# A change to a kernel

A Trainium2 kernel in raw Bass. Each change is traced through the code before it is run; then its result is given, and at the end why.

## The inputs

From the reference program:

~~~python
D_MODEL = 1024
BATCH = 1
SEQ = 512
DEPTH = 2
CTX_LEN = 256
GRID_W = 64
HEAD_DIM = 64
N_HEADS_A = (D_MODEL // 2) // HEAD_DIM
N_KV_A = N_HEADS_A // 4
GQA_GROUP = N_HEADS_A // N_KV_A
WINDOW = 128
BLOCK = 128
BAND = BLOCK + 2 * WINDOW
CONV_CH = D_MODEL // 4
CONV_W = 3
DIFF_DIM = 32
N_HEADS_C = (D_MODEL // 4) // (2 * DIFF_DIM)
N_EXPERTS = 16
EXPERT_FF = D_MODEL
CAPACITY_FACTOR = 2
ROPE_THETA = 10000.0
EPS = 1e-6
NEG_INF = -1e30
A_Q = N_HEADS_A * HEAD_DIM
A_KV = N_KV_A * HEAD_DIM
C_QK = N_HEADS_C * 2 * DIFF_DIM
C_V = N_HEADS_C * 2 * DIFF_DIM
PROJ_SPLITS = (A_Q, A_KV, A_KV, CONV_CH, CONV_CH, CONV_CH, C_QK, C_QK, C_V)
PROJ_DIM = A_Q + 2 * A_KV + 3 * CONV_CH + 2 * C_QK + C_V
MIX_DIM = A_Q + CONV_CH + C_V
kernel_name = 'hybrid_parallel_heads_ec_moe_dit'
_drawn_inputs = setup_inputs
def setup_inputs(seed: int = 0) -> dict:
    key = jax.random.key(seed)
    ks = jax.random.split(key, 20)
    D = D_MODEL
    f32 = jnp.float32
    def nrm(k, shape, s):
        return jax.random.normal(k, shape, f32) * s
    return {
        'x': nrm(ks[0], (BATCH, SEQ, D), 1.0),
        'c': nrm(ks[1], (BATCH, D), 1.0),
        'ctx': nrm(ks[2], (BATCH, CTX_LEN, D), 1.0),
        'c_ctx': nrm(ks[3], (D,), 1.0),
        'w_ada': nrm(ks[4], (DEPTH, D, 6 * D), 0.5 * D ** -0.5),
        'b_ada': nrm(ks[5], (DEPTH, 6 * D), 0.02),
        'norm1': 1.0 + nrm(ks[6], (DEPTH, D), 0.02),
        'norm2': 1.0 + nrm(ks[7], (DEPTH, D), 0.02),
        'w_in': nrm(ks[8], (DEPTH, D, PROJ_DIM), D ** -0.5),
        'w_out': nrm(ks[9], (DEPTH, MIX_DIM, D), MIX_DIM ** -0.5),
        'attn_sink': nrm(ks[10], (DEPTH, N_HEADS_A), 0.5),
        'conv_w': nrm(ks[11], (DEPTH, CONV_W, CONV_CH), CONV_W ** -0.5),
        'diff_lambda': nrm(ks[12], (DEPTH, 4, DIFF_DIM), 0.1),
        'diff_subln': 1.0 + nrm(ks[13], (DEPTH, 2 * DIFF_DIM), 0.02),
        'router': nrm(ks[14], (DEPTH, D, N_EXPERTS), D ** -0.5),
        'w_gate': nrm(ks[15], (DEPTH, N_EXPERTS, D, EXPERT_FF), D ** -0.5),
        'w_up': nrm(ks[16], (DEPTH, N_EXPERTS, D, EXPERT_FF), D ** -0.5),
        'w_down': nrm(ks[17], (DEPTH, N_EXPERTS, EXPERT_FF, D), EXPERT_FF ** -0.5),
        'norm_final': 1.0 + nrm(ks[18], (D,), 0.02),
    }
def setup_inputs(seed=0):
    import zlib
    import numpy as np
    out = dict(_drawn_inputs(seed))
    spreads = {}
    factors = {'norm1': 5.367,
     'norm2': 6.235,
     'attn_sink': 8.0,
     'diff_subln': 190.915,
     'norm_final': 23.819,
     'diff_lambda': 2.739}
    for name, (base, spread) in spreads.items():
        noise = np.random.default_rng([zlib.crc32(name.encode()), seed]).standard_normal(out[name].shape)
        drawn = base * np.exp(spread * noise) if base else spread * noise
        out[name] = __import__('jax').numpy.asarray(drawn.astype(out[name].dtype))
    for name, factor in factors.items():
        out[name] = (out[name] * factor).astype(out[name].dtype)
    return out
~~~

## The kernel

This version passes the check below. Parts that the changes do not touch are left out, as marked.

~~~python
import math
from contextlib import ExitStack
import numpy as np
import concourse.bass as bass
from concourse import mybir
F32 = mybir.dt.float32
F32R = mybir.dt.float32r
BF16 = mybir.dt.bfloat16
U32 = mybir.dt.uint32
ALU = mybir.AluOpType
ACT = mybir.ActivationFunctionType
AX_X = mybir.AxisListType.X
P = 128
# ... lines 14 to 19 left out
HEAD = 64
DIFF = 32
CAPACITY_FACTOR = 2
CONV_W = 3
SMALL_LOADS = 10
def rope_tables(seq):
# ... lines 26 to 37 left out
    tab = np.concatenate(parts, 1)
    return np.ascontiguousarray(tab.reshape(seq // P, P, -1).transpose(1, 0, 2))
def by_partition(w, rows, cols=None):
# ... lines 41 to 46 left out
def build_program(nc, x, c, ctx, c_ctx, w_ada, b_ada, norm1, norm2, w_in, w_out, attn_sink, conv_w,
                  diff_lambda, diff_subln, router, w_gate, w_up, w_down, norm_final, rope, out):
    DEPTH, D = norm1.shape
    PROJ = 256 * w_in.shape[1]
    SEQ, CTX = x.shape[1], ctx.shape[1]
    NX, NC = SEQ // P, CTX // P
    NB = NX + NC
    T = NB * P
    KD = D // P
    NE = router.shape[2]
    F = w_gate.shape[5]
    KF = F // P
    CAPX, CAPC = CAPACITY_FACTOR * SEQ // NE, CAPACITY_FACTOR * CTX // NE
    CAP = CAPX + CAPC
# ... lines 61 to 69 left out
    def sb(name, shape, dt=F32):
        return es.enter_context(nc.sbuf_tensor(name, shape, dt))
    def sem(name):
        return es.enter_context(nc.semaphore(name))
# ... lines 74 to 77 left out
    arena = sb("arena", [P, 25360])
    BIG = 7680
# ... lines 80 to 107 left out
    n_x = [area(BIG + 8448 + D * n, D) for n in range(3)]
    n_n = [area(BIG + 8448 + 3072 + D * n, D) for n in range(2)]
    n_j = area(BIG + 8448 + 5120, D)
    o_x = [area(BIG + D * n, D) for n in range(3)]
    o_n = [area(BIG + 3072 + D * n, D) for n in range(2)]
    o_h = [area(BIG + 5120 + D * n, 8, P) for n in range(2)]
    g1row = [area(BIG + 7168, D), area(BIG + 8192, D)]
    o_t = area(BIG + 9216, D)
    xg = area(BIG + 10240, D)
    sg = area(BIG + 12032, F)
    hrow = area(BIG + 13056, F)
    yg = area(BIG + 14080, D)
    work = area(BIG + 16128, SEQ)
    g2row = area(BIG + 16640, D)
    sqd = kd
    xs = [area(BIG + 5120 + 8 * CAP * n, 8, CAP) for n in range(2)]
    hTs = area(BIG + 5120 + 16 * CAP, 6, P)
    ident = sb("ident", [P, P])
    identb = sb("identb", [P, P], BF16)
# ... lines 127 to 133 stand in the diff
    pack = sb("pack", [P, 62])
    bcol = sb("bcol", [P, DEPTH, 48])
    cs = sb("cs", [P, KD, 32])
    modrow = sb("modrow", [P, 512])
    modsum = sb("modsum", [P, 4, 2])
    mod = sb("mod", [P, DEPTH, 48, 2])
    acol = sb("acol", [P, DEPTH, 2, KD, 2])
    sinkb = sb("sinkb", [P, DEPTH, HW])
    lamr = arena[:, 2 * P:2 * P + DEPTH * 4 * DIFF]
    lamp = sb("lamp", [P, DEPTH, 2, DIFF])
    lam2 = sb("lam2", [P, DEPTH, 2])
    nlam = sb("nlam", [P, DEPTH])
    sublc = sb("sublc", [P, DEPTH])
    stat = sb("stat", [P, 3, NB])
    smx = sb("smx", [P, 3, 8])
# ... lines 149 to 160 stand in the diff
    gcur = sb("gcur", [P, 2])
    gidx = sb("gidx", [CAP, 1], U32)
    sidx = sb("sidx", [P, 2], U32)
    perch = sb("perch", [1, 5, 2])
    psum = es.enter_context(nc.psum_tensor("psum", [P, 4096], F32))
    def bank(b, n=512, off=0):
        return psum[:, b * 512 + off:b * 512 + off + n]
# ... lines 168 to 195 left out
    free = sem("ring_free")
    landed = [sem(f"ring_landed{s}") for s in range(RING)]
    def slot(n, k):
        return ring[:, n % RING, :].rearrange("p (k m) -> p k m", k=k)
    def arrive(e, n):
        e.wait_ge(landed[n % RING], 16 * (n // RING + 1))
# ... lines 202 to 211 left out
    dch = sem("dve_chain")
# ... lines 213 to 222 left out
    def dlink(e, ins):
        chains["d"] += 1
        ins.then_inc(dch, 1)
        e.wait_ge(dch, chains["d"])
    def alink(e, ins):
        chains["a"] += 1
        ins.then_inc(ach, 1)
        e.wait_ge(ach, chains["a"])
    def plink(e, ins):
        chains["p"] += 1
        ins.then_inc(pch, 1)
        e.wait_ge(pch, chains["p"])
    def nq(l):
        return NB if l < DEPTH - 1 else NX
# ... lines 237 to 285 left out
    def signals(l):
        n = nq(l)
        s = dict.fromkeys("xn rt nt hd ha kvc ta ke vdc tb kde".split(), NB)
        s |= dict.fromkeys("pa pb".split(), NB - 1)
        s |= dict.fromkeys("rope ropeb".split(), NX)
        s |= dict.fromkeys("qe qde x1 ort orc oxn ot od oa lg".split(), n)
        s |= dict.fromkeys("S nm exp".split(), 16 * n)
        s |= dict.fromkeys("rc scaled T c4".split(), 8 * n)
        s |= dict.fromkeys("rl first".split(), 4 * n)
        s |= dict.fromkeys("AV mix".split(), 6 * n)
        s |= dict(dnorm=2 * n)
        s |= dict(cm=6 if l < DEPTH - 1 else 3, cx=3, ce=conv_results(l, 99))
# ... lines 298 to 304 stand in the diff
        s |= {f"{name}{j}": 16 * len(range(j, n, 3)) for j in range(3) for name in ("ox", "stx")}
        s |= {f"stn{j}": 16 * len(range(j, n, 2)) for j in range(2)}
        return s
    SIGNALS = [signals(l) for l in range(DEPTH)]
    stage_sem = {name: sem(name) for name in SIGNALS[0]}
    class Layer:
        def __init__(self, l):
            self.base = {name: sum(SIGNALS[j][name] for j in range(l)) for name in stage_sem}
        def __getitem__(self, name):
            return stage_sem[name]
        def __call__(self, name, value):
            return stage_sem[name], value + self.base[name]
    LS = [Layer(l) for l in range(DEPTH)]
    def mixc(k):
        return convo[:, k - 4, :] if k in (4, 5) else hT[:, k, :]
    def toks(b):
        return slice(b * P, (b + 1) * P)
    def stream(b):
        return 0 if b < NX else 1
# ... lines 324 to 338 left out
    def done_o(l, t):
        return LS[l]("po", t + 1) if t < nq(l) - 1 else (free, where[("wout", l)] + 4)
# ... lines 341 to 358 left out
    def _(sp):
        def load(n):
            if n >= RING:
                sp.wait_ge(free, n - RING + 1)
            src, k = units[n]
            sp.dma_start(slot(n, k), src).then_inc(landed[n % RING], 16)
        n = 0
        sp.wait_ge(s_cload, 16 * SMALL_LOADS)
        for l in range(DEPTH):
            base = where[("exp", l)]
            while n < base:
# ... lines 370 to 372 left out
                if n == where[("wout", 0)]:
                    for m, (src, k) in enumerate(ada_stream):
                        if m < ADA_SLOTS:
                            sp.wait_ge(free, ADA_SLOT + m + 1)
                        else:
                            sp.wait_ge(ada_free, m - ADA_SLOTS + 1)
                        sp.dma_start(slot(ADA_SLOT + m % ADA_SLOTS, k), src).then_inc(ada_landed[m % ADA_SLOTS], 16)
# ... lines 380 to 383 left out
            def load_matrix(which, expert, e, m0):
                for q in range(4):
                    m = base + m0 + q
                    sp.wait_ge(free, unit_no(l, e, m0 + q) + (1 - RING))
                    src = wv[which][expert, q] if isinstance(expert, int) else wv[which][bass.ds(expert, 1), q]
                    sp.dma_start(slot(m, 2), src).then_inc(landed[m % RING], 16)
# ... lines 390 to 398 left out
            n = base + UNITS_E * NE
    @block.gpsimd
    def _(pool):
        pool.memset(ident[:], 0.0)
        pool.memset(identb[:], 0.0)
        pool.memset(masks[:], 0.0)
        pool.memset(sel[:], 0.0)
# ... lines 406 to 414 stand in the diff
                               pattern=[[-1, P]], channel_multiplier=1)
        pool.affine_select(out=masks[:, 0, :], in_=masks[:, 0, :], compare_op=ALU.is_ge, fill=MASKED, base=0,
                           pattern=[[1, P]], channel_multiplier=-1)
        pool.affine_select(out=masks[:, 1, :], in_=masks[:, 1, :], compare_op=ALU.is_ge, fill=MASKED, base=0,
# ... lines 419 to 425 stand in the diff
            def rows(b):
                if l == 0:
                    return x[0, toks(b), :] if b < NX else ctx[0, (b - NX) * P:(b - NX + 1) * P, :]
                return res[toks(b), :]
            if l:
                pool.wait_ge(*LS[l - 1]("sc", 16 * NE))
                pool.wait_ge(*LS[l - 1]("sk", 16 * NE))
            pool.dma_start(ropet, rope).then_inc(L["tab"], 16)
            for t in range(NB):
                if t >= 3:
                    pool.wait_ge(*L("xn", t - 2))
                pool.dma_start(n_x[t % 3], rows(t)).then_inc(L[f"nx{t % 3}"], 16)
            for st in ATT[l]:
                if st.kind == "D":
# ... lines 440 to 442 left out
                    pool.tensor_scalar(p0, p0, smx[:, 2, u % 8:u % 8 + 1], None, ALU.mult).then_inc(L["first"], 1)
            tq = nq(l) * P
            pool.wait_ge(*L("mix", 2 * nq(l)))
            pool.tensor_tensor(sqd[:, :, 0:tq], dout[:, :, 0:tq], dout[:, :, 0:tq], ALU.mult).then_inc(L["dsq"], 1)
            pool.wait_ge(*L("AV", 6 * nq(l)))
            for t in range(3):
                pool.dma_start(o_x[t % 3], rows(t)).then_inc(L[f"ox{t % 3}"], 16)
            for t in range(nq(l)):
                pool.wait_ge(*L("x1", t + 1))
                pool.dma_start(res[toks(t), :], o_x[t % 3]).then_inc(L[f"stx{t % 3}"], 16)
                pool.wait_ge(*L("oxn", t + 1))
                pool.dma_start(xnd[toks(t), :], o_n[t % 2]).then_inc(L[f"stn{t % 2}"], 16)
                if t + 3 < nq(l):
                    pool.wait_ge(*L(f"stx{t % 3}", 16 * (t // 3 + 1)))
                    pool.dma_start(o_x[t % 3], rows(t + 3)).then_inc(L[f"ox{t % 3}"], 16)
            for j in range(3):
                pool.wait_ge(*L(f"stx{j}", 16 * len(range(j, nq(l), 3))))
            for j in range(2):
                pool.wait_ge(*L(f"stn{j}", 16 * len(range(j, nq(l), 2))))
            n_tok = CAP if l < DEPTH - 1 else CAPX
            pool.wait_ge(*L("ri", 1))
# ... lines 464 to 490 left out
            with pool.Fori(0, NE - 2) as e:
                pool.wait_ge(*L("gat", e * 16 + 32))
                pool.wait_ge(*L("xt", e + 2))
                pool.tensor_copy(gidx[0:n_tok, :], iT[0:n_tok, bass.ds(e + 2, 1)]).then_inc(L["gi"], 1)
# ... lines 495 to 498 left out
                pool.tensor_copy(sidx[:, 0:1], jT[:, 0, bass.ds(e, 1)]).then_inc(L["gi"], 1)
                if both:
                    pool.tensor_copy(sidx[:, 1:2], jT[:, 1, bass.ds(e, 1)]).then_inc(L["gi"], 1)
# ... lines 502 to 520 left out
        pool.dma_start(g1row[0], norm_final.rearrange("(a n) -> a n", a=1).broadcast_to([P, D])).then_inc(s_nf, 16)
        for t in range(3):
            pool.dma_start(o_x[t], res[toks(t), :]).then_inc(f_in[t % 3], 16)
        for t in range(NX):
            pool.wait_ge(f_out, t + 1)
            pool.dma_start(out[0, toks(t), :], o_x[t % 3]).then_inc(s_end, 16)
            if t + 3 < NX:
                pool.wait_ge(s_end, 16 * (t + 1))
                pool.dma_start(o_x[t % 3], res[toks(t + 3), :]).then_inc(f_in[t % 3], 16)
        pool.wait_ge(s_end, 16 * NX)
    @block.scalar
    def _(act):
# ... lines 533 to 545 left out
        for l in range(DEPTH):
            act.dma_start(rout[:, l], router[l].rearrange("(k p) e -> p k e", p=P)).then_inc(s_rout, 16)
# ... lines 548 to 554 left out
        for l in range(DEPTH):
# ... lines 556 to 563 left out
            for i in range(NB + 2):
                if i < NB:
# ... lines 566 to 568 left out
                    for k in range(4, 8):
                        ins = act.activation(hT[:, k, toks(t)], bank(1, P, (k - 4) * P), ACT.Identity,
                                             bias=mod[:, l, k, s:s + 1], scale=acol[:, l, 0, k, s:s + 1])
# ... lines 572 to 574 left out
                if 1 <= i <= NB:
# ... lines 576 to 590 left out
                    act.activation(v_sb[:, t, :], bank(kb, P, P), ACT.Copy).then_inc(L["kvc"], 1)
                if i >= 2:
                    t = i - 2
                    if t < nq(l):
                        act.wait_ge(*L("ta", t + 1))
                        act.activation(qT[:, :, toks(t)], bank(6).rearrange("p (a m) -> p a m", a=4), ACT.Copy,
                                       scale=HEAD ** -0.5).then_inc(L["qe"], 1)
            for i in range(NB + 1):
# ... lines 599 to 608 left out
                if i >= 1 and i - 1 < nq(l):
                    t = i - 1
                    act.wait_ge(*L("tb", t + 1))
                    act.activation(qdT[:, :, toks(t)], bank(6, 256).rearrange("p (a m) -> p a m", a=2), ACT.Copy,
                                   scale=DIFF ** -0.5).then_inc(L["qde"], 1)
            act.wait_ge(*L("ropeb", NX))
            act.wait_ge(*L("tb", NB))
            steps = ATT[l]
            def exponent(st, x):
# ... lines 618 to 622 left out
                act.activation(prob[u % NPROB][:, 0:st.width], psum[:, s0:s0 + st.width], ACT.Exp,
                               bias=smx[:, 0, u % 8:u % 8 + 1], accum_out=smx[:, 1, u % 8:u % 8 + 1]
                               ).then_inc(L["exp"], 1)
            for i in range(len(steps) + 2):
                j, part = conv_piece(l, i - 1)
                if part in ("high", "ctx") and j < 2:
                    act.wait_ge(*conv_done(l, j, part))
                    at, n = (1, SEQ) if part == "high" else (PADX + 1, CTX)
                    act.activation(upad[:, j, at:at + n], bank(6, n), ACT.Copy).then_inc(L["ce"], 1)
# ... lines 632 to 634 left out
                if i >= 2:
# ... lines 636 to 638 left out
                        act.wait_ge(*L("AV", reader_before(l, st.i)))
                    for x, buf in enumerate(st.pt):
                        at, n = turned_at(st, x), len(st.blocks)
                        ins = act.activation(PT[buf][:, 0:n, :],
                                             psum[:, at:at + n * P].rearrange("p (a m) -> p a m", a=n), ACT.Copy)
                    ins.then_inc(L["c4"], 1)
                    if i >= 4 and sums_here(l, steps[i - 4]):
# ... lines 646 to 676 stand in the diff
                act.activation(sg[:, 0:n_col], psum[:, 1024:1024 + n_col], ACT.Silu).then_inc(L["silu"], 1)
            for e, _ in body_experts(act):
                silu(e, unit_no(l, e, UP) if isinstance(e, int) and e == 0
                     else unit_no(l, e, GATE + 4 - UNITS_E))
            silu(NE - 1, unit_no(l, NE - 1, GATE + 4 - UNITS_E))
        for t in range(NX):
            act.wait_ge(f_in[t % 3], 16 * (t // 3 + 1))
            alink(act, act.activation(o_n[t % 2], o_x[t % 3], ACT.Square, accum_out=stat[:, 0, t:t + 1]))
            act.activation(stat[:, 1, t:t + 1], stat[:, 0, t:t + 1], ACT.Sqrt, bias=eps[:], scale=1.0 / D
                           ).then_inc(f_rms, 1)
    @block.tensor
    def _(pe):
        mm, tr = pe.matmul, pe.transpose
        pe.wait_ge(s_const, 1)
        pe.wait_ge(s_cload, 16 * SMALL_LOADS)
        tr(bank(0, 62), packr, ident[0:62, 0:62])
        tr(bank(1, 96), packb, ident[0:96, 0:96]).then_inc(s_pack, 1)
        pe.wait_ge(s_cs, 1)
        def ada_mm(gi, at=0):
# ... lines 696 to 698 left out
            for h in range(2):
# ... lines 700 to 709 left out
                ins.then_inc(free if gi < 4 else ada_free, 1)
# ... lines 711 to 720 left out
        for l in range(DEPTH):
            L = LS[l]
            last = l == DEPTH - 1
            for i in range(NB + 2):
# ... lines 725 to 735 left out
                if 1 <= i <= NB:
# ... lines 737 to 739 left out
                    if t >= 2:
                        pe.wait_ge(*L("kvc", t - 1))
                        pe.wait_ge(*L("rope", min(t - 1, NX)))
                    for j in range(3):
# ... lines 744 to 751 left out
                        if t == (NX if last and j < 2 else NB) - 1:
                            ins.then_inc(free, 1)
                        elif j == 2:
                            ins.then_inc(L["pa"], 1)
                if i >= 2:
# ... lines 757 to 768 left out
                    tr(bank(7, P, P), rk[t % 2][:, P:2 * P], ident[:]).then_inc(L["ta"], 1)
            for i in range(NB + 1):
                if i < NB:
# ... lines 772 to 774 left out
                    else:
                        pe.wait_ge(*L("vdc", t - 1))
                        pe.wait_ge(*L("ropeb", min(t - 1, NX)))
                    for j in range(3):
# ... lines 779 to 790 left out
                        if t == (NX if last and j < 1 else NB) - 1:
                            ins.then_inc(free, 1)
# ... lines 793 to 816 left out
            def scores(st):
# ... lines 818 to 829 left out
                for at, n, k0 in pieces:
                    for x in range(2):
                        s0 = scores_at(st, x) + at
                        if st.kind == "D":
                            g = 2 * st.n + x
                            rows, c = slice(32 * (g % 4), 32 * (g % 4) + 32), g // 4
                            q, key = qdT[rows, c, toks(st.b)], kd[rows, c, k0:k0 + n]
                        else:
                            rows = slice(64 * x, 64 * x + 64)
# ... lines 839 to 854 left out
            def beside(i):
                j, part = conv_piece(l, i)
                if part:
# ... lines 858 to 862 left out
                    t0, n, ks = dict(low=(0, SEQ, range(4)), high=(0, SEQ, range(4, 8)), ctx=(SEQ, CTX, range(8)))[part]
# ... lines 864 to 866 left out
                    if cc and part == conv_pieces(l)[-1][1]:
                        ins.then_inc(free, 1)
                    elif part != "low":
                        ins.then_inc(L["cm" if part == "high" else "cx"], 1)
# ... lines 871 to 890 left out
            def values(st):
# ... lines 892 to 908 left out
                for n, kb in enumerate(st.blocks):
                    for x in range(2):
# ... lines 911 to 914 left out
                        ins = mm(psum[64 * x:64 * x + 64, a0:a0 + P], v, PT[bufs[x]][:, n, :], start=n == 0,
# ... lines 916 to 921 left out
            for i in range(len(steps) + 3):
# ... lines 923 to 925 left out
                if i >= 3 and steps[i - 3].closes and steps[i - 3].kind == "D":
                    values(steps[i - 3])
                if 2 <= i < len(steps) + 2:
                    turn(steps[i - 2])
                if i >= 3 and steps[i - 3].kind == "W":
                    values(steps[i - 3])
            pe.wait_ge(*L("mix", 6 * nq(l)))
            for r in range(1 if last else 2):
                for k in range(KD):
# ... lines 935 to 1002 stand in the diff
                for k in range(KD):
                    ins = tr(bank(0, CAP, k * P), xg[0:CAP, k * P:(k + 1) * P], ident[0:CAP, 0:CAP])
                ins.then_inc(L["xt"], 1)
            def product(e, m0, b, lhs, lhs_c, between=None):
                for q in range(4):
                    if q == 2 and between:
                        between(e)
                    m = base + m0 + q
                    pe.wait_ge(landed[m % RING], e * 16 + 16 * (m // RING + 1))
                    for kk in range(2):
                        k = 2 * q + kk
                        w = slot(m, 2)[:, kk, :]
                        if last:
                            for n in range(2):
                                ins = mm(psum[64 * n:64 * n + 64, b * 512:(b + 1) * 512], lhs(k),
                                         w[:, n * 512:(n + 1) * 512], start=k == 0, stop=k == KD - 1)
                        else:
                            for n in range(2):
                                for g in range(2):
                                    r0 = 64 * n + 32 * g
# ... lines 1023 to 1027 left out
                    ins.then_inc(free, 1)
# ... lines 1029 to 1044 left out
            for e, par in body_experts(pe, written_out=not last):
# ... lines 1046 to 1050 left out
                pe.wait_ge(*L("hs", e + 1))
                product(e, DOWN, 6, latent_mid, context_mid)
            e = NE - 1
            product(e, UP, 4, latent_in(1), context_in(1))
            turn_gated(e)
            pe.wait_ge(*L("hs", e + 1))
            product(e, DOWN_LAST, 6, latent_mid, context_mid)
# ... lines 1058 to 1063 stand in the diff
        dve.wait_ge(s_pack, 1)
        dve.tensor_copy(bcol[:].rearrange("p l k -> p (l k)"), bank(1, 96))
        dlink(dve, dve.tensor_copy(pack[:], bank(0, 62)))
        for l in range(DEPTH):
            ts(sublc[:, l:l + 1], pack[:, 60 + l:61 + l], 1.0 - lam_init(l), None, ALU.mult)
        lv = lamr.rearrange("p (a two d) -> p a two d", two=2, d=DIFF)
        dlink(dve, tt(lamp[:].rearrange("p l j d -> p (l j) d"), lv[:, :, 0, :], lv[:, :, 1, :], ALU.mult))
        dve.sem_inc(s_packc, 1)
        dve.tensor_reduce(lam2[:].rearrange("p l j -> p (l j)"), lamp[:].rearrange("p l j d -> p (l j) d"),
                          axis=AX_X, op=ALU.add).then_inc(s_lamx, 1)
        dve.wait_ge(s_lam, 1)
        for l in range(DEPTH):
            stt(nlam[:, l:l + 1], lam2[:, l, 1:2], lam_init(l), lam2[:, l, 0:1], ALU.subtract, ALU.subtract)
        def ada_row(gi, b=0):
# ... lines 1078 to 1080 left out
            if gi < 4:
                dve.wait_ge(free, where[("ada", l, g)] + 2)
# ... lines 1083 to 1085 left out
        def ada_col(gi, b=1):
# ... lines 1087 to 1090 left out
            tt(mod[:, l, 4 * g:4 * g + 4, :], modsum[:],
               bcol[:, l, 4 * g:4 * g + 4].unsqueeze(2).broadcast_to([P, 4, 2]), ALU.add).then_inc(s_col, 1)
            if g in (3, 9):
                which = 0 if g == 3 else 1
                dve.wait_ge(s_col, gi + 1)
                c0 = 8 if g == 3 else 32
                n0 = 16 + 16 * which + 8 * l
                stt(acol[:, l, which], mod[:, l, c0:c0 + 8, :], 1.0,
                    pack[:, n0:n0 + 8].unsqueeze(2).broadcast_to([P, 8, 2]), ALU.add, ALU.mult).then_inc(s_acol, 1)
# ... lines 1100 to 1113 left out
        for l in range(DEPTH):
            L = LS[l]
            last = l == DEPTH - 1
            dve.wait_ge(*L("tab", 16))
            def normed(t):
# ... lines 1119 to 1122 left out
                ts(n_n[t % 2], n_x[t % 3], stat[:, 2, t:t + 1], None, ALU.mult).then_inc(L["xn"], 1)
            normed(0)
            for i in range(NB + 2):
# ... lines 1126 to 1134 left out
                if 1 <= i <= NB and i - 1 < NX:
# ... lines 1136 to 1139 left out
                    tab = ropet[:, t, 0:2 * HEAD]
# ... lines 1141 to 1160 left out
            for i in range(NB + 1):
# ... lines 1162 to 1165 left out
                if i < NX:
# ... lines 1167 to 1172 left out
                    dve.wait_ge(*(L("ropeb", t) if t else L("rope", NX)))
# ... lines 1174 to 1177 left out
                    tt(rq[t % 2], rq[t % 2], rtmp, ALU.add).then_inc(L["ropeb"], 1)
# ... lines 1179 to 1192 left out
            def mixed(st):
                dve.wait_ge(*L("AV", st.pair + 1))
                a0 = values_at(st)
                if sums_here(l, st):
                    dve.tensor_copy(dms[:, 0, 0:nq(l)].rearrange("p t c h -> p (t c h)"),
                                    psum[:, a0 + 256:a0 + 256 + 4 * nq(l)]).then_inc(L["dss"], 1)
                if gain_chunk(l, st):
                    t, cc = gain_chunk(l, st)
                    stt(hT[:, 6 + cc, toks(t)], dout[:, cc, toks(t)], sublc[:, l:l + 1], psum[:, a0 + P:a0 + 2 * P],
                        ALU.mult, ALU.mult).then_inc(L["dnorm"], 1)
                dve.tensor_copy((dout[:, st.n // 2, :] if st.kind == "D" else mixc(st.n))[:, toks(st.b)],
                                psum[:, a0:a0 + P]).then_inc(L["mix"], 1)
# ... lines 1205 to 1226 left out
            for i in range(len(steps) + 4):
# ... lines 1228 to 1236 left out
                if i >= 6 and sums_here(l, steps[i - 6]):
                    dve.wait_ge(*L("drt", 1))
                    dve.reciprocal(dms[:, 2, 0:nq(l)], dms[:, 1, 0:nq(l)]).then_inc(L["dsr"], 1)
                if i < len(steps):
                    maximum(steps[i], 0)
                if 1 <= i <= len(steps):
# ... lines 1243 to 1245 left out
                    dve.reciprocal(smx[:, 2, u:u + 2], smx[:, 1, u:u + 2]).then_inc(L["rc"], 1)
                if i < len(steps):
                    maximum(steps[i], 1)
                if 1 <= i <= len(steps) and steps[i - 1].kind == "D":
# ... lines 1250 to 1253 left out
                    tt(r, r, nlam[:, l:l + 1], ALU.mult).then_inc(L["rl"], 1)
                if 1 <= i <= len(steps):
# ... lines 1256 to 1258 left out
                    if st.kind == "D":
                        dve.wait_ge(*L("rl", st.i + 1))
                        dve.wait_ge(*L("first", st.i + 1))
                        stt(p0, p1, smx[:, 2, u + 1:u + 2], p0, ALU.mult, ALU.add).then_inc(L["scaled"], 1)
                    else:
                        dve.wait_ge(*L("rc", st.i + 1))
                        ts(p0, p0, smx[:, 2, u:u + 1], None, ALU.mult)
                        ts(p1, p1, smx[:, 2, u + 1:u + 2], None, ALU.mult).then_inc(L["scaled"], 1)
                if i >= 3 and i - 3 < len(steps) and steps[i - 3].closes and steps[i - 3].kind == "D":
                    mixed(steps[i - 3])
                if part in ("high", "ctx") and j // 2 == 1:
                    taps(j, part, i - 1)
# ... lines 1271 to 1297 stand in the diff
            lgt = bank(6, nb * NE).rearrange("p (b e) -> p b e", e=NE)
            av = aff[:, 0:nb, :]
            def per_block(col):
                return affm[:, col, 0:nb].unsqueeze(2).broadcast_to([P, nb, NE])
            dve.wait_ge(*L("lg", nb))
            dlink(dve, dve.tensor_reduce(affm[:, 0, 0:nb], lgt, axis=AX_X, op=ALU.max))
            tt(av, lgt, per_block(0), ALU.subtract).then_inc(L["asub"], 1)
# ... lines 1305 to 1339 stand in the diff
            def rows_in(e, par):
                dve.wait_ge(*L("xt", e + 1))
                for s, a, b in parts:
                    ins = tt(xs[par][:, :, a:b], turned[:, :, a:b],
                             acol[:, l, 1, :, s:s + 1].broadcast_to([P, 8, b - a]), ALU.mult)
                ins.then_inc(L["xm"], 1)
                dve.wait_ge(*L("xm", e + 1))
                for s, a, b in parts:
                    ins = tt(xs[par][:, :, a:b], xs[par][:, :, a:b],
                             mod[:, l, 24:32, s:s + 1].broadcast_to([P, 8, b - a]), ALU.add)
                ins.then_inc(L["xs"], 1)
            def gated(e, units_done):
                dve.wait_ge(free, units_done)
                dve.wait_ge(*L("silu", e + 1))
                tt(hrow[:, 0:n_col], psum[:, 2048:2048 + n_col], sg[:, 0:n_col], ALU.mult).then_inc(L["he"], 1)
            def hidden_out(e):
                dve.wait_ge(*L("th", e + 1))
                dve.tensor_copy(hTs[:, 0:n_col // P, :], psum[:, 0:n_col].rearrange("p (f m) -> p f m", m=P)
                                ).then_inc(L["hs"], 1)
            def rows_out(e, units_done):
                dve.wait_ge(*L("yf", e + 1))
                dve.tensor_copy(gcur[:, 0:n_set], gT[:, 0:n_set, e] if isinstance(e, int)
# ... lines 1362 to 1367 stand in the diff
                ins.then_inc(L["yg"], 1)
            rows_in(0, 0)
            for e, par in body_experts(dve):
                if not (isinstance(e, int) and e == 0):
                    rows_out(e - 1, unit_no(l, e, DOWN + 4 - UNITS_E))
                rows_in(e + 1, 1 - par)
                gated(e, unit_no(l, e, UP + 4))
# ... lines 1375 to 1382 left out
        for t in range(NX):
            dve.wait_ge(f_rms, t + 1)
            dlink(dve, dve.reciprocal(stat[:, 2, t:t + 1], stat[:, 1, t:t + 1]))
            stt(o_x[t % 3], o_x[t % 3], stat[:, 2, t:t + 1], g1row[0], ALU.mult, ALU.mult).then_inc(f_out, 1)
# ... lines 1387 to 1406 left out
~~~

## The check

Each version is built for the chip and then run in the instruction-level simulator with its race detector on. The run must end, and the outputs must be finite and agree with the reference within bounds. A version can fail by a data race, a semaphore race, a deadlock, NaN or inf, wrong values, a read of memory that it has not written, or a refusal by the build. The simulator fills memory that was never written with NaN and refuses most reads of bytes that still belong to an earlier tile.

## Change 1, to the kernel above

~~~diff
--- before.py
+++ after.py
@@ -127,7 +127,8 @@
     masks = sb("masks", [P, 2, P], BF16)
     halves = sb("halves", [P, 2])
     dms = sb("dms", [P, 3, NB, 2, 2])
-    sel = sb("sel", [48, NE])
+    LISTS = 80
+    sel = sb("sel", [LISTS, NE])
     eps = sb("eps", [P, 1])
     packr = arena[0:62, 0:P]
     packb = arena[0:96, P:2 * P]
@@ -149,12 +150,16 @@
     rout = sb("rout", [P, DEPTH, KD, NE])
     aff = sb("aff", [P, NB, NE])
     affm = sb("affm", [P, 2, NB])
-    aff48 = sb("aff48", [P, NX, 48])
-    vals = sb("vals", [48, CAPX])
-    idx = sb("idx", [48, CAPX], U32)
-    vpad = sb("vpad", [48, P])
-    ipad = sb("ipad", [48, P])
-    hpad = sb("hpad", [48, P])
+    afft = sb("afft", [P, 2, 96])
+    vals = sb("vals", [LISTS, CAPX])
+    idx = sb("idx", [LISTS, CAPX], U32)
+    vpad = sb("vpad", [LISTS, P])
+    ipad = sb("ipad", [LISTS, P])
+    high = sb("high", [P, 2 * NE])
+    first = sb("first", [P, NE])
+    apart = sb("apart", [P, NE])
+    token = sb("token", [P, NE])
+    spread = sb("spread", [P, 4])
     gT = sb("gT", [P, 2, NE])
     iT = sb("iT", [CAP, NE], U32)
     jT = sb("jT", [P, 2, NE], U32)
@@ -298,7 +303,7 @@
         s |= dict.fromkeys("dsq dss drt dsr asub aexp aff aT pad rows ri".split(), 1)
         s |= dict.fromkeys("xt xm xs gc silu he th hs yg".split(), NE)
         gates = 3 if l < DEPTH - 1 else 2
-        s |= dict(tab=16, gx=gates, gxe=gates, po=n - 1,
+        s |= dict(tab=16, gx=gates, gxe=gates - 1, g2e=1, po=n - 1,
                   gat=16 * NE, sc=16 * NE, sk=16 * NE if l < DEPTH - 1 else 0, yf=NE + 1,
                   gi=gates * (NE - 2))
         s |= {f"nx{j}": 16 * len(range(j, NB, 3)) for j in range(3)}
@@ -406,9 +411,8 @@
         pool.memset(eps[:], EPS)
         pool.memset(cs[:], 0.0)
         pool.memset(vpad[:], 0.0)
-        pool.memset(hpad[:], 0.0)
         pool.memset(perch[:], 0.0)
-        pool.memset(aff48[:], -1.0)
+        pool.memset(afft[:], -1.0)
         plink(pool, pool.memset(ipad[:], 0.0))
         for t in (ident, identb):
             pool.affine_select(out=t[:], in_=t[:], compare_op=ALU.not_equal, fill=1.0, base=0,
@@ -419,7 +423,9 @@
                            pattern=[[-1, P]], channel_multiplier=1)
         plink(pool, pool.affine_select(out=sel[:], in_=sel[:], compare_op=ALU.not_equal, fill=1.0, base=0,
                                        pattern=[[-1, NE]], channel_multiplier=1))
-        pool.affine_select(out=sel[:], in_=sel[:], compare_op=ALU.not_equal, fill=1.0, base=-32,
+        plink(pool, pool.affine_select(out=sel[:], in_=sel[:], compare_op=ALU.not_equal, fill=1.0, base=-32,
+                                       pattern=[[-1, NE]], channel_multiplier=1))
+        pool.affine_select(out=sel[:], in_=sel[:], compare_op=ALU.not_equal, fill=1.0, base=-64,
                            pattern=[[-1, NE]], channel_multiplier=1).then_inc(s_const, 1)
         for l in range(DEPTH):
             L = LS[l]
@@ -646,31 +652,29 @@
                         act.wait_ge(*L("dss", 1))
                         act.activation(dms[:, 1, 0:nq(l)], dms[:, 0, 0:nq(l)], ACT.Sqrt, bias=eps[:]).then_inc(L["drt"], 1)
             act.wait_ge(s_acol, 2 * l + 2)
-            for i in range(nq(l) + 1):
-                if i < nq(l):
-                    t = i
-                    act.wait_ge(*L("x1", t + 1))
-                    if t >= 2:
-                        act.wait_ge(*L("ot", t - 1))
-                        act.wait_ge(*L(f"stn{t % 2}", 16 * (t // 2)))
-                    alink(act, act.activation(o_n[t % 2], o_x[t % 3], ACT.Square, accum_out=stat[:, 0, t:t + 1]))
-                    act.activation(stat[:, 1, t:t + 1], stat[:, 0, t:t + 1], ACT.Sqrt, bias=eps[:], scale=1.0 / D
-                                   ).then_inc(L["ort"], 1)
-                if i >= 1:
-                    t, s = i - 1, stream(i - 1)
-                    act.wait_ge(*L("ot", t + 1))
-                    if t >= 2:
-                        act.wait_ge(*L("lg", t - 1))
-                    for k in range(4, 8):
-                        ins = act.activation(o_h[t % 2][:, k, :], bank(5, P, (k - 4) * P), ACT.Identity,
-                                             bias=mod[:, l, 24 + k, s:s + 1], scale=acol[:, l, 1, k, s:s + 1])
-                    ins.then_inc(L["oa"], 1)
-                if i < nq(l):
-                    t = i
-                    act.wait_ge(*L("orc", t + 1))
-                    act.activation(o_n[t % 2], o_x[t % 3], ACT.Copy, scale=stat[:, 2, t:t + 1]).then_inc(L["oxn"], 1)
+            for t in range(nq(l)):
+                s = stream(t)
+                act.wait_ge(*L("x1", t + 1))
+                if t >= 2:
+                    act.wait_ge(*L("ot", t - 1))
+                    act.wait_ge(*L(f"stn{t % 2}", 16 * (t // 2)))
+                alink(act, act.activation(o_n[t % 2], o_x[t % 3], ACT.Square, accum_out=stat[:, 0, t:t + 1]))
+                act.activation(stat[:, 1, t:t + 1], stat[:, 0, t:t + 1], ACT.Sqrt, bias=eps[:], scale=1.0 / D
+                               ).then_inc(L["ort"], 1)
+                act.wait_ge(*L("orc", t + 1))
+                act.activation(o_n[t % 2], o_x[t % 3], ACT.Copy, scale=stat[:, 2, t:t + 1]).then_inc(L["oxn"], 1)
+                act.wait_ge(*L("ot", t + 1))
+                if t >= 2:
+                    act.wait_ge(*L("lg", t - 1))
+                for k in range(4, 8):
+                    ins = act.activation(o_h[t % 2][:, k, :], bank(5, P, (k - 4) * P), ACT.Identity,
+                                         bias=mod[:, l, 24 + k, s:s + 1], scale=acol[:, l, 1, k, s:s + 1])
+                ins.then_inc(L["oa"], 1)
             act.wait_ge(*L("asub", 1))
             act.activation(aff[:, 0:nq(l), :], aff[:, 0:nq(l), :], ACT.Exp).then_inc(L["aexp"], 1)
+            act.wait_ge(*L("gx", 2 if l == DEPTH - 1 else 3))
+            n_col = 512 if l == DEPTH - 1 else 768
+            act.activation(g2row[:, 0:n_col], psum[:, 0:n_col], ACT.Copy).then_inc(L["g2e"], 1)
             n_col = 512 if l == DEPTH - 1 else 768
             def silu(e, units_done):
                 act.wait_ge(free, units_done)
@@ -935,68 +939,76 @@
                     ins = mm(bank(4 + 2 * r, P, k * P), mod[:, l, 16 + k, r:r + 1].broadcast_to([P, P]), ident[:],
                              start=True, stop=True)
                 ins.then_inc(L["gx"], 1)
-            pe.wait_ge(*L("gxe", 1))
-            for k in range(KD):
-                r0, c0 = 64 * (k // 4), 2048 + (k % 4) * P
-                ins = mm(psum[r0:r0 + CAPX, c0:c0 + P], mod[:, l, 40 + k, 0:1].broadcast_to([P, CAPX]),
-                         ident[:], start=True, stop=True)
-            if not last:
+            def second_gates():
+                pe.wait_ge(*L("x1", nq(l) - 1))
                 for k in range(KD):
-                    r0, c0 = 32 * (k // 2), 2560 + (k % 2) * P
-                    ins = mm(psum[r0:r0 + CAPC, c0:c0 + P], mod[:, l, 40 + k, 1:2].broadcast_to([P, CAPC]),
+                    r0, c0 = 64 * (k // 4), (k % 4) * P
+                    ins = mm(psum[r0:r0 + CAPX, c0:c0 + P], mod[:, l, 40 + k, 0:1].broadcast_to([P, CAPX]),
                              ident[:], start=True, stop=True)
-            ins.then_inc(L["gx"], 1)
+                if not last:
+                    for k in range(KD):
+                        r0, c0 = 32 * (k // 2), 512 + (k % 2) * P
+                        ins = mm(psum[r0:r0 + CAPC, c0:c0 + P], mod[:, l, 40 + k, 1:2].broadcast_to([P, CAPC]),
+                                 ident[:], start=True, stop=True)
+                ins.then_inc(L["gx"], 1)
             wo = where[("wout", l)]
             pe.wait_ge(*L("dnorm", 2 * nq(l)))
             if l == 0:
                 pe.wait_ge(s_rout, 16 * DEPTH)
-            for i in range(nq(l) + 2):
+            def mixed_rows(t, ks):
+                for k in ks:
+                    if t == 0 and k % 2 == 0:
+                        arrive(pe, wo + k // 2)
+                    for n in range(2):
+                        ins = mm(bank(2 * (t % 2) + n), mixc(k)[:, toks(t)], slot(wo + k // 2, 2)[:, k % 2, n * 512:(n + 1) * 512],
+                                 start=k == 0, stop=k == KD - 1)
+                    if t == nq(l) - 1 and k % 2 == 1:
+                        ins.then_inc(free, 1)
+                if t < nq(l) - 1 and ks[-1] == KD - 1:
+                    ins.then_inc(L["po"], 1)
+            def turned_rows(t):
+                pe.wait_ge(*L("oxn", t + 1))
+                if t == 0:
+                    pe.wait_ge(*L("gxe", 1 if last else 2))
+                else:
+                    pe.wait_ge(*L("od", t))
+                    pe.wait_ge(*L("oa", t))
+                for k in range(KD):
+                    ins = tr(bank(4, P, k * P), o_n[t % 2][:, k * P:(k + 1) * P], ident[:])
+                ins.then_inc(L["ot"], 1)
+            def logits(t):
+                pe.wait_ge(*L("od", t + 1))
+                pe.wait_ge(*L("oa", t + 1))
+                for k in range(KD):
+                    ins = mm(bank(6, NE, t * NE), o_h[t % 2][:, k, :], rout[:, l, k, :], start=k == 0, stop=k == KD - 1)
+                ins.then_inc(L["lg"], 1)
+            for i in range(nq(l) + 1):
                 if i < nq(l):
-                    t = i
-                    if t >= 2:
-                        pe.wait_ge(*L("x1", t - 1))
-                    for k in range(KD):
-                        if t == 0 and k % 2 == 0:
-                            arrive(pe, wo + k // 2)
-                        for n in range(2):
-                            ins = mm(bank(2 * (t % 2) + n), mixc(k)[:, toks(t)], slot(wo + k // 2, 2)[:, k % 2, n * 512:(n + 1) * 512],
-                                     start=k == 0, stop=k == KD - 1)
-                        if t == nq(l) - 1 and k % 2 == 1:
-                            ins.then_inc(free, 1)
-                    if t < nq(l) - 1:
-                        ins.then_inc(L["po"], 1)
-                if 1 <= i <= nq(l):
-                    t = i - 1
-                    pe.wait_ge(*L("oxn", t + 1))
-                    if t == 0:
-                        pe.wait_ge(*L("gxe", 2 if last else 3))
-                    else:
-                        pe.wait_ge(*L("od", t))
-                        pe.wait_ge(*L("oa", t))
-                    for k in range(KD):
-                        ins = tr(bank(4, P, k * P), o_n[t % 2][:, k * P:(k + 1) * P], ident[:])
-                    ins.then_inc(L["ot"], 1)
-                if i >= 2:
-                    t = i - 2
-                    pe.wait_ge(*L("od", t + 1))
-                    pe.wait_ge(*L("oa", t + 1))
-                    for k in range(KD):
-                        ins = mm(bank(6, NE, t * NE), o_h[t % 2][:, k, :], rout[:, l, k, :], start=k == 0, stop=k == KD - 1)
-                    ins.then_inc(L["lg"], 1)
-            NR = NE if last else 48
+                    if i >= 2:
+                        pe.wait_ge(*L("x1", i - 1))
+                    mixed_rows(i, range(0, 4))
+                else:
+                    second_gates()
+                if i >= 1:
+                    turned_rows(i - 1)
+                if i < nq(l):
+                    mixed_rows(i, range(4, 6))
+                if i >= 1:
+                    logits(i - 1)
+                if i < nq(l):
+                    mixed_rows(i, range(6, 8))
+            NR = 48 if last else LISTS
             pe.wait_ge(*L("aff", 1))
-            for b in range(NX):
-                ins = tr(psum[0:NR, 3584 + b * P:3584 + (b + 1) * P], aff48[:, b, 0:NR], ident[:])
+            for b in range(2):
+                ins = tr(psum[0:NR, 3584 + b * P:3584 + (b + 1) * P], afft[:, b, 0:NR], ident[:])
             ins.then_inc(L["aT"], 1)
             pe.wait_ge(*L("pad", 1))
-            mm(bank(7, NE), vpad[0:NE, :], sel[0:NE, :], start=True, stop=True)
-            mm(bank(7, NE, NE), hpad[0:NE, :], sel[0:NE, :], start=True, stop=True)
-            if not last:
-                mm(bank(6, NE), vpad[32:48, :], sel[32:48, :], start=True, stop=True)
-                mm(bank(6, NE, NE), hpad[32:48, :], sel[32:48, :], start=True, stop=True)
-            mm(psum[0:CAP, 3584 + 2 * NE:3584 + 3 * NE], ipad[0:NR, 0:CAP], sel[0:NR, :], start=True, stop=True
-               ).then_inc(L["rows"], 1)
+            for n, r0 in enumerate((0, 32) if last else (0, 32, 64)):
+                mm(bank(7, NE, 2 * n * NE), vpad[r0:r0 + NE, :], sel[r0:r0 + NE, :], start=True, stop=True)
+                ins = mm(bank(7, NE, (2 * n + 1) * NE), ipad[r0:r0 + NE, :], sel[r0:r0 + NE, :], start=True, stop=True)
+            ins.then_inc(L["rows"], 1)
             pe.wait_ge(*L("ri", 1))
+            pe.wait_ge(*L("g2e", 1))
             base = where[("exp", l)]
             def turn_rows(e):
                 pe.wait_ge(*L("gat", e * 16 + 16))
@@ -1058,6 +1070,12 @@
     @block.vector
     def _(dve):
         tt, ts, stt = dve.tensor_tensor, dve.tensor_scalar, dve.scalar_tensor_tensor
+        dve.memset(spread[:, 0:1], 2.0)
+        dve.memset(spread[:, 2:3], 4.0)
+        for h in range(2):
+            dve.memset(spread[64 * h:64 * h + 64, 1:2], float(h))
+        for j in range(4):
+            dve.memset(spread[32 * j:32 * j + 32, 3:4], float(4 * SEQ + j))
         dlink(dve, dve.memset(halves[:], 0.0))
         for h in range(2):
             dve.memset(halves[64 * h:64 * h + 64, h:h + 1], 1.0 / HEAD)
@@ -1271,27 +1289,22 @@
             for r in range(1 if last else 2):
                 dve.wait_ge(*L("gx", r + 1))
                 dve.tensor_copy(g1row[r], bank(4 + 2 * r, D)).then_inc(L["gxe"], 1)
-            dve.wait_ge(*L("gx", 2 if last else 3))
             n_col = 512 if last else 768
-            dve.tensor_copy(g2row[:, 0:n_col], psum[:, 2048:2048 + n_col]).then_inc(L["gxe"], 1)
-            for i in range(nq(l) + 1):
-                if i < nq(l):
-                    t = i
-                    dve.wait_ge(*done_o(l, t))
-                    dve.wait_ge(*L(f"ox{t % 3}", 16 * (t // 3 + 1)))
-                    dlink(dve, tt(o_t, bank(2 * (t % 2), D), g1row[stream(t)], ALU.mult))
-                    tt(o_x[t % 3], o_x[t % 3], o_t, ALU.add).then_inc(L["x1"], 1)
-                    dve.wait_ge(*L("ort", t + 1))
-                    dve.reciprocal(stat[:, 2, t:t + 1], stat[:, 1, t:t + 1]).then_inc(L["orc"], 1)
-                if i >= 1:
-                    t, s = i - 1, stream(i - 1)
-                    dve.wait_ge(*L("ot", t + 1))
-                    if t >= 2:
-                        dve.wait_ge(*L("lg", t - 1))
-                    for k in range(4):
-                        ins = ts(o_h[t % 2][:, k, :], bank(4, P, k * P), acol[:, l, 1, k, s:s + 1],
-                                 mod[:, l, 24 + k, s:s + 1], ALU.mult, ALU.add)
-                    ins.then_inc(L["od"], 1)
+            for t in range(nq(l)):
+                s = stream(t)
+                dve.wait_ge(*done_o(l, t))
+                dve.wait_ge(*L(f"ox{t % 3}", 16 * (t // 3 + 1)))
+                dlink(dve, tt(o_t, bank(2 * (t % 2), D), g1row[s], ALU.mult))
+                tt(o_x[t % 3], o_x[t % 3], o_t, ALU.add).then_inc(L["x1"], 1)
+                dve.wait_ge(*L("ort", t + 1))
+                dve.reciprocal(stat[:, 2, t:t + 1], stat[:, 1, t:t + 1]).then_inc(L["orc"], 1)
+                dve.wait_ge(*L("ot", t + 1))
+                if t >= 2:
+                    dve.wait_ge(*L("lg", t - 1))
+                for k in range(4):
+                    ins = ts(o_h[t % 2][:, k, :], bank(4, P, k * P), acol[:, l, 1, k, s:s + 1],
+                             mod[:, l, 24 + k, s:s + 1], ALU.mult, ALU.add)
+                ins.then_inc(L["od"], 1)
             if last:
                 dve.memset(xg[CAPX:CAP, :], 0.0)
             nb = nq(l)
@@ -1305,35 +1318,46 @@
             dve.wait_ge(*L("aexp", 1))
             dlink(dve, dve.tensor_reduce(affm[:, 0, 0:nb], av, axis=AX_X, op=ALU.add))
             dlink(dve, dve.reciprocal(affm[:, 1, 0:nb], affm[:, 0, 0:nb]))
-            if not last:
-                tt(aff48[:, 0:NC, 32:48], aff[:, NX:NB, :],
-                   affm[:, 1, NX:NB].unsqueeze(2).broadcast_to([P, NC, NE]), ALU.mult)
-            tt(aff48[:, :, 0:NE], aff[:, 0:NX, :], affm[:, 1, 0:NX].unsqueeze(2).broadcast_to([P, NX, NE]),
-               ALU.mult).then_inc(L["aff"], 1)
-            NR = NE if last else 48
-            wk = work[0:NR, :]
+            for n in range(2 if last else 3):
+                ins = tt(afft[:, :, 32 * n:32 * n + NE], aff[:, 2 * n:2 * n + 2, :],
+                         affm[:, 1, 2 * n:2 * n + 2].unsqueeze(2).broadcast_to([P, 2, NE]), ALU.mult)
+            ins.then_inc(L["aff"], 1)
+            NR = 48 if last else LISTS
+            wk = work[0:NR, 0:2 * P]
             dve.wait_ge(*L("aT", 1))
-            dlink(dve, dve.tensor_copy(wk, psum[0:NR, 3584:4096]))
+            dlink(dve, dve.tensor_copy(wk, psum[0:NR, 3584:3584 + 2 * P]))
             for r in range(CAPX // 8):
                 v8, i8 = vals[0:NR, 8 * r:8 * r + 8], idx[0:NR, 8 * r:8 * r + 8]
                 dlink(dve, dve.max(v8, wk))
                 dlink(dve, dve.max_index(i8, v8, wk))
                 dlink(dve, dve.match_replace(wk, v8, wk, -1.0))
-            for h in range(2):
-                dve.tensor_copy(vpad[0:NE, 64 * h:64 * h + 64], vals[0:NE, :])
-                ts(hpad[0:NE, 64 * h:64 * h + 64], idx[0:NE, :], 2.0, float(h), ALU.mult, ALU.add)
-            if not last:
-                for j in range(4):
-                    dve.tensor_copy(vpad[32:48, 32 * j:32 * j + 32], vals[32:48, 0:CAPC])
-                    ts(hpad[32:48, 32 * j:32 * j + 32], idx[32:48, 0:CAPC], 4.0, float(4 * SEQ + j), ALU.mult, ALU.add)
-                ts(ipad[32:48, CAPX:CAP], idx[32:48, 0:CAPC], float(SEQ), None, ALU.add)
-            dve.tensor_copy(ipad[0:NE, 0:CAPX], idx[0:NE, :]).then_inc(L["pad"], 1)
+            def copies(ap, n):
+                return ap.unsqueeze(1).broadcast_to([NE, P // n, n])
+            for pad, lists in ((vpad, vals), (ipad, idx)):
+                dve.tensor_copy(pad[0:NE, :].rearrange("p (h c) -> p h c", h=2), copies(lists[0:NE, :], CAPX))
+                ins = ts(pad[32:48, :].rearrange("p (h c) -> p h c", h=2), copies(lists[32:48, ::-1], CAPX),
+                         float(2 * P) if pad is ipad else 0.0, None, ALU.add)
+                if not last:
+                    ins = dve.tensor_copy(pad[64:80, :].rearrange("p (h c) -> p h c", h=4),
+                                          copies(lists[64:80, 0:CAPC], CAPC))
+            ins.then_inc(L["pad"], 1)
             n_set = 1 if last else 2
             dve.wait_ge(*L("rows", 1))
-            for s in range(n_set):
-                dve.tensor_copy(gT[:, s, :], bank(7 - s, NE))
-                dve.tensor_copy(jT[:, s, :], bank(7 - s, NE, NE))
-            dve.tensor_copy(iT[:, 0:NE], psum[0:CAP, 3584 + 2 * NE:3584 + 3 * NE]).then_inc(L["ri"], 1)
+            low_v, low_i, ctx_v, ctx_i = [bank(7, NE, n * NE) for n in (0, 1, 4, 5)]
+            dlink(dve, dve.tensor_copy(high[:], bank(7, 2 * NE, 2 * NE)))
+            tt(first[:], low_v, high[:, 0:NE], ALU.is_ge)
+            dlink(dve, tt(apart[:], low_i, high[:, NE:2 * NE], ALU.subtract))
+            dlink(dve, tt(apart[:], apart[:], first[:], ALU.mult))
+            dlink(dve, tt(token[:], high[:, NE:2 * NE], apart[:], ALU.add))
+            ins = dve.tensor_copy(iT[0:CAPX, :], token[0:CAPX, :])
+            if not last:
+                ins = ts(iT[CAPX:CAP, :], ctx_i[CAPX:CAP, :], float(SEQ), None, ALU.add)
+            ins.then_inc(L["ri"], 1)
+            tt(gT[:, 0, :], low_v, high[:, 0:NE], ALU.max)
+            ts(jT[:, 0, :], token[:], spread[:, 0:1], spread[:, 1:2], ALU.mult, ALU.add)
+            if not last:
+                dve.tensor_copy(gT[:, 1, :], ctx_v)
+                ts(jT[:, 1, :], ctx_i, spread[:, 2:3], spread[:, 3:4], ALU.mult, ALU.add)
             dve.wait_ge(*L("ri", 1))
             parts = [(0, 0, CAPX)] if last else [(0, 0, CAPX), (1, CAPX, CAP)]
             turned = psum[:, 0:1024].rearrange("p (k m) -> p k m", k=8)
@@ -1362,6 +1386,8 @@
                                 else gT[:, 0:n_set, bass.ds(e, 1)]).then_inc(L["gc"], 1)
                 dve.wait_ge(*L("gc", e + 1))
                 dve.wait_ge(free, units_done)
+                if isinstance(e, int) and e == 0:
+                    dve.wait_ge(*L("g2e", 1))
                 ins = stt(yg[:, 0:512], bank(6), gcur[:, 0:1], g2row[:, 0:512], ALU.mult, ALU.mult)
                 if not last:
                     ins = stt(yg[:, 512:768], bank(7, 256), gcur[:, 1:2], g2row[:, 512:768], ALU.mult, ALU.mult)
~~~

### Trace

1. The hunks in order.
- `sel` grows to `[LISTS, NE]`, `LISTS = 80`.
- `aff48` and `hpad` go. `afft [P,2,96]`, `high`, `first`, `apart`, `token` and `spread` come, and `vals`, `idx`, `vpad`, `ipad` get 80 rows.
- `gxe` becomes `gates - 1`, and `g2e=1` is new.
- Pool memsets `afft`, and `sel` gets a third diagonal at base -64.
- ACT runs its out-projection loop unskewed, and copies PSUM 0:768 into `g2row`.
- PE moves the second gates to banks 0 and 1, splits the projection by k, transposes `afft` into bank 7, and writes the selections into bank 7.
- DVE fills `spread`, loops unskewed, sorts half lists and merges them; `rows_out` gains a `g2e` wait.

2. Sizes. SEQ=512 and CTX=256 give NX=4, NC=2, NB=6, NE=16, CAPX=64, CAPC=32, CAP=96. Per partition `aff48` (768 B) and `hpad` (512 B) leave; `afft` (768), `high` (128), three buffers of 64 and `spread` (16) arrive. The sum shrinks.

3. Does the out projection deadlock? Take l=0, nq=6. At i=0 PE runs ks 0:4, 4:6 and 6:8, then `po`=1. DVE does x1=1, ACT does ort, DVE orc, ACT oxn=1, and both stop at `ot` 1. At i=1 PE runs `mixed_rows(1, range(0,4))`, then `turned_rows(0)`, which needs oxn 1 and gxe 2. DVE made both `gxe` increments before its loop. `ot`=1 releases od and oa, PE goes on to `logits(0)`, finishes k=6,7 and gives `po`=2. Middle trip i=3: x1≥2 was reached before oxn 2, and `turned_rows(2)` needs oxn 3, which follows `po` 3 from i=2. At i=5 the odd k give four `free` increments, matching `done_o`'s `+4`. At i=6 `second_gates` waits x1≥5, then `turned_rows(5)` needs oxn 6, which rests on those increments. No cycle; the last layer with nq=4 runs alike.

4. Are the projection banks reused too early? Tile i uses banks 0,1 or 2,3. Tile 2 waits x1≥1, so DVE has read tile 0. `turned_rows(t)` waits od(t) and oa(t) before rewriting 4 and 5. ACT's `o_h[t % 2]` writes wait lg(t-1), as do DVE's. The split accumulation stays intact, because the groups between its pieces start in banks 4, 5 and 6, not in its own banks.

5. Can the second gates overwrite tile 4's product, or be overwritten? They use bank 0, and bank 1 from column 512. Tile nq-2 (4 or 2) is the last even one and x1≥nq-1 says DVE read it. Row blocks of 64 by four columns cover all 128 partitions by 512, and blocks of 32 by two cover 256 columns. ACT waits gx 3 (2 when last), equal to the increments. PE waits g2e before `turn_rows` refills banks 0 and 1. That wait also reaches DVE's first read of `g2row` through xt, even if no trip of `rows_out` sees the integer 0.

6. Lists. `afft[:, :, 32n:32n+16]` takes `aff` blocks 2n and 2n+1: tokens 0..255, 256..511 and the context. The other columns hold -1 from Pool's memset. Two transposes give `[80, 256]` (48 rows last), and `work[0:NR, 0:2 * P]` reads just those columns. Eight rounds of eight fill 64 entries. Rows 16:32 and 48:64 of the lists are never read by the later matmuls.

7. Does the merge choose the right 64? Low is descending and the high list is reversed with `::-1`, so position c pairs low[c] with high[63-c]. Taking the larger of each such pair is exactly the top 64 of the union. `token = high_i + (low_i - high_i) * first` gives the matching index, exact in fp32 below 512, and high indices get +256. The sort order changes, but each gate travels with its token.

8. Index tables. `vpad` repeats its list in columns 0:64 and 64:128, so partition 64h+c holds entry c. `spread` gives token*2+h, the old formula. Context has four copies of 32, and 4*idx+2048+j is the old formula too. `iT[CAPX:CAP]` reads `ctx_i[64:96]`, which is copy j=2, entries 0..31, plus 512. In the last layer `iT[64:96]` keeps old values, and `gidx[0:n_tok]` with n_tok=64 leaves them out.

9. `jT` is now written after `ri`; can Pool read it early? Pool's loop copies `jT` only after `L("xt", e + 2)`, at least 2. Turning expert 1 refills banks 0 and 1, which DVE reads in `rows_in(0, 0)`, after `jT` in DVE's order. The wait that would hold PE for that read is among the lines left out, as are the waits at 495 to 498. `gT` is read only by DVE, behind linked instructions.

10. Operands. Each `tt` on bank 7 has one PSUM input with an SBUF one. The two pointer scalars of `spread` are both fp32. Partition starts are 0, 32, 64 or 96. `dlink` follows each value that the next instruction reads; `first` precedes a linked instruction on the same engine. A step of -1 is an ordinary step in the Vector engine's modes; the slicing support of the builder is not printed.

11. Bank 7 row tiles. The removed code sent `vpad[32:48]` to bank 6. Now r0=0, 32, 64 with K=16 all write bank 7, all four quadrants, back to back with no wait. The Trainium skill's PSUM page says that writes from different row tiles into one bank at the same time collide, and that software must keep them apart; it also says that matmuls start and complete in program order. The TensorE page shows row tiles overlapping by design. So silicon is exposed here. The columns are disjoint (0:32, 32:64, 64:96) and every group is one `start=True, stop=True` matmul, so in-order execution gives right values. Whether the race detector judges two instructions of one queue by row tile is not shown.

12. Is bank 7 free later? DVE reads `ctx_v` after `ri`, while PE fills only banks 0 and 1. The DOWN products into 6 and 7 wait `hs`, which DVE gives later. ACT's `g2row` read is in banks 0 and 1, and DVE's reads by then are in 6 and 7.

13. Weighing: waits, counts, merge and indices close on printed lines. The riskiest new access is the three row tiles in bank 7; only queue order and disjoint columns hold it, so a bank conflict is the leading way to fail. `jT` after `ri` comes next, held by the xt wait. The forecast is a pass, with real doubt over step 11.

Verdict before the run: it passes the check (chance of passing: 62 in 100).

### Result

The version failed with a data race.

~~~text
RaceCondition: Single-core race (core 0)
READ(arena) without proper synchronization with prior op WRITE(arena) which is DVE instruction #506, but this READ is only synchronized with DVE instructions through #505.
Prior Instruction I-11086 : DVE TensorCopy wait:S[gx]>=1 out=[dt.float32@arena_set+14848:[[25360, 128], [1, 1024]]] in=[dt.float32@psum_set+2048:[[4096, 128], [1, 1024]]]  update:S[gxe]++1
Current Instruction I-11091 : DVE TensorTensor wait:S[ox0]>=16 out=[dt.float32@arena_set+16896:[[25360, 128], [1, 1024]]] in=[dt.float32@psum_set:[[4096, 128], [1, 1024]], dt.float32@arena_set+14848:[[25360, 128], [1, 1024]]] op=AluOpType.mult  update:S[dve_chain]++1
~~~

## Trying a fix

The prior write is DVE's copy of bank 4 into `g1row[0]`: `BIG+7168` is 14848. The current read is tile 0's `tt(o_t, ..., g1row[stream(t)])`, now `g1row[s]`, writing `o_t` at 16896. The copy increments `gxe`, but DVE never waits on it, and queue order does not complete a write. Formerly PE waited `gxe` 1 before the second gates, and DVE waited for their `gx` before its loop, so the copy was ordered through PE. The change deleted DVE's wait and moved those gates past the tiles. `po` 1 now follows no `gxe` wait; PE's first is in `turned_rows(0)`. A repair needs DVE to wait for its copies before the loop: two, or one when `last`. Tile 4's `g1row[1]` is already covered through `turned_rows(0)`.

~~~diff
--- before.py
+++ after.py
@@ -1290,4 +1290,5 @@
                 dve.wait_ge(*L("gx", r + 1))
                 dve.tensor_copy(g1row[r], bank(4 + 2 * r, D)).then_inc(L["gxe"], 1)
+            dve.wait_ge(*L("gxe", 1 if last else 2))
             n_col = 512 if last else 768
             for t in range(nq(l)):
~~~

The wait counts exactly the increments of the layer, `gates - 1`, so both rows are complete before any tile reads one. The copies depend only on `gx` from the first gates, which PE issues before the projection, so no cycle arises. No count or space changes. What remains is a later fault hidden by this one: the row tiles in bank 7, the reversed lists, or `jT` after `ri`, whose ordering likely rests on left-out waits. Chance of passing: 80 in 100.

The patched version failed with a data race.

~~~text
PsumBankConflict: PSUM bank conflict (core 0): PE WRITE(psum) and the earlier PE WRITE(psum) both use PSUM bank 7, partitions 0-31, and nothing orders them: the earlier instruction is PE instruction #1894 and engine PE is only synchronized with PE instructions through #1892. PSUM collision: two Tensor Engine matmuls from different row tiles (stationary operands at SBUF partitions 0 and 32, tiling mode 32x128) write the same PSUM bank quadrant (partitions 0-127 and 0-127) without ordering. The PE array runs different row tiles of one tiling mode concurrently; on trn2 this is NRT error 1004 (PSUM_COLLISION) at 4 or more fp32 columns per matmul and silently wrong sums at 1-2 columns. Order the two with a semaphore wait, or put them on different banks. (neuron-cc's scheduler fences such pairs, in a pass concourse does not run; Tile serializes the accesses to each PSUM bank.)
[cut]
~~~

### A second try, on top of the first

The first race is gone: the run now reaches the fault that step 11 named. The loop over `r0` gives row tiles at partitions 0, 32 and, when not `last`, 64, and `bank(7, ...)` for all. The message names 0 and 32, mode 32x128, bank 7; PE instruction #1894 is the earlier write, and PE is synchronized only through #1892. Its end is cut. Disjoint columns do not help, since the collision is per bank and quadrant. The removed code had bank 6 for `vpad[32:48]`. A repair needs one bank per row tile, here `7 - n`, and the same banks in DVE's reads. That covers the tile at 64 too. Bank 6 was read before `aff`; bank 5 was released by the last `oa`, which `logits` awaits. A semaphore would add counts.

~~~diff
--- before.py
+++ after.py
@@ -1005,6 +1005,6 @@
             pe.wait_ge(*L("pad", 1))
             for n, r0 in enumerate((0, 32) if last else (0, 32, 64)):
-                mm(bank(7, NE, 2 * n * NE), vpad[r0:r0 + NE, :], sel[r0:r0 + NE, :], start=True, stop=True)
-                ins = mm(bank(7, NE, (2 * n + 1) * NE), ipad[r0:r0 + NE, :], sel[r0:r0 + NE, :], start=True, stop=True)
+                mm(bank(7 - n, NE), vpad[r0:r0 + NE, :], sel[r0:r0 + NE, :], start=True, stop=True)
+                ins = mm(bank(7 - n, NE, NE), ipad[r0:r0 + NE, :], sel[r0:r0 + NE, :], start=True, stop=True)
             ins.then_inc(L["rows"], 1)
             pe.wait_ge(*L("ri", 1))
@@ -1345,6 +1345,6 @@
             n_set = 1 if last else 2
             dve.wait_ge(*L("rows", 1))
-            low_v, low_i, ctx_v, ctx_i = [bank(7, NE, n * NE) for n in (0, 1, 4, 5)]
-            dlink(dve, dve.tensor_copy(high[:], bank(7, 2 * NE, 2 * NE)))
+            low_v, low_i, ctx_v, ctx_i = [bank(b, NE, at) for b, at in ((7, 0), (7, NE), (5, 0), (5, NE))]
+            dlink(dve, dve.tensor_copy(high[:], bank(6, 2 * NE)))
             tt(first[:], low_v, high[:, 0:NE], ALU.is_ge)
             dlink(dve, tt(apart[:], low_i, high[:, NE:2 * NE], ALU.subtract))
~~~

Each bank now receives two matmuls of a single row tile, so no pair from different row tiles shares a bank. The new risk is bank 5: DVE reads the context there after `ri`, and the UP product writes banks 4 and likely 5. That product consumes `xs`, which DVE makes after those reads, though PE's wait for `xs` is left out. The cut message may have hidden further conflicts, and the merge has not yet been compared with the reference. Chance of passing: 77 in 100.

The patched version passed the check.

The run confirms both parts together: the wait on `gxe` and one bank per row tile end the reported faults, and the outputs computed from the merged lists agree with the reference within the bounds; the patched version was not run on a chip. Both parts cure. The wait holds tile 0 for `g1row[1]` too, in layer 0, though the first reader of that row is tile 4. That the UP product reaches bank 5 when not `last` follows from `gated`, which reads `psum[:, 2048:2048 + n_col]` with 768 columns; that it comes after DVE's reads of that bank rests on PE's wait for `xs`, which is among the lines left out.

## Why change 1 failed

Before the change a round trip through PE protected `g1row[0]`: PE's `gxe` wait, then the second gates' `gx`, on which DVE waited. By the first message and the Trainium skill's Vector page, queue order does not make a same-engine read-after-write on DVE safe; it needs a wait or an explicit drain. Harm on a chip is unclear: that page reports stale reads without one, but also that one intervening DVE op removed them, and layer 0 has the `g1row[1]` copy between. The last layer has none there (not run on a chip).

The second rule, from the second message and the skill's PSUM page: writes from different row tiles of one tiling mode into one bank and quadrant need to be ordered, as the message puts it with a semaphore wait, or to go to separate banks. Before the change `vpad[32:48]` and `hpad[32:48]`, which are one row tile, went to bank 6, apart from the row tile at partition 0.

The trace in hindsight. Step 3 is right that there is no deadlock, but it stopped short. It said "DVE made both `gxe` increments before its loop" and used that only to rule out deadlock; whether DVE's own read of `g1row` waits for those copies was never asked. Step 1 noted that the gates and the copy moved, but no step listed the removed `dve.wait_ge(*L("gx", 2 if last else 3))` and what it ordered. The printed code showed it: `.then_inc(L["gxe"], 1)` is no `dlink`, and no DVE wait before the t=0 multiply depends on it.

Step 10's "`dlink` follows each value that the next instruction reads" holds for the merge but not for this pair, so step 13's "waits, counts, merge and indices close" was false for the waits.

Step 11 found the second fault, and left open whether the checker judges row tiles within one queue. It does: once the first race was gone, the run refused the shared bank. Step 13 rightly called that bank the riskiest new access, but forecast a pass although step 11 had already found silicon exposed. The fault was reason enough to forecast a failure.

To carry over. When a change moves a block to another engine or later in the order, list every wait that leaves with it, and check what each also ordered, including a write and a later read on one engine that were ordered only by a round trip through another. When it sends matmuls of different row tiles of one tiling mode to one PSUM bank and quadrant, order them with a wait or give each row tile its own bank.
